# A change to a kernel

A Trainium2 kernel in Tile. Each change is traced through the code before it is run; then its result is given, and at the end why.

## The inputs

From the reference program:

~~~python
D_MODEL = 2048
BATCH = 1
SEQ = 256
DEPTH = 2
GRID_W = 64
CTX_LEN = 256
N_MLA_HEADS = 8
Q_RANK = 512
KV_RANK = 256
QK_NOPE = 128
QK_ROPE = 64
V_HEAD = 128
QK_HEAD = QK_NOPE + QK_ROPE
ATTN_SCALE = QK_HEAD ** -0.5
MLA_IN = Q_RANK + KV_RANK + QK_ROPE
MLA_OUT = N_MLA_HEADS * V_HEAD
Q_BLOCK = 128
ROPE_AXIS = QK_ROPE // 2
ROPE_FREQS = ROPE_AXIS // 2
ROPE_THETA = 10000.0
POOL_WIDTH = D_MODEL // 2
POOL_WINDOWS = (2, 4, 8, 16)
POOL_GROUPS = len(POOL_WINDOWS)
POOL_GROUP = POOL_WIDTH // POOL_GROUPS
IN_WIDTH = MLA_IN + POOL_WIDTH
EVEN_MIX_WIDTH = MLA_OUT + POOL_WIDTH
FOURIER_GROUPS = 4
FOURIER_GROUP = D_MODEL // FOURIER_GROUPS
D_FF = 4 * D_MODEL
EPS = 1e-6
N_EVEN = (DEPTH + 1) // 2
N_ODD = DEPTH // 2
kernel_name = 'hybrid_mla_pool_fourier_dit'
_drawn_inputs = setup_inputs
def setup_inputs(seed: int = 0) -> dict:
    key = jax.random.key(seed)
    ks = jax.random.split(key, 20)
    def nrm(k, shape, scale):
        return jax.random.normal(k, shape, jnp.float32) * scale
    return {
        'x': nrm(ks[0], (BATCH, SEQ, D_MODEL), 1.0),
        'c': nrm(ks[1], (BATCH, D_MODEL), 1.0),
        'ctx': nrm(ks[2], (BATCH, CTX_LEN, D_MODEL), 1.0),
        'c_ctx': nrm(ks[3], (D_MODEL,), 1.0),
        'w_mod': nrm(ks[4], (DEPTH, D_MODEL, 6 * D_MODEL), 0.5 * D_MODEL ** -0.5),
        'b_mod': nrm(ks[5], (DEPTH, 6 * D_MODEL), 0.02),
        'norm1': 1.0 + nrm(ks[6], (DEPTH, D_MODEL), 0.05),
        'norm2': 1.0 + nrm(ks[7], (DEPTH, D_MODEL), 0.05),
        'w_in': nrm(ks[8], (N_EVEN, D_MODEL, IN_WIDTH), D_MODEL ** -0.5),
        'q_norm': 1.0 + nrm(ks[9], (N_EVEN, Q_RANK), 0.05),
        'w_uq': nrm(ks[10], (N_EVEN, Q_RANK, N_MLA_HEADS * QK_HEAD), Q_RANK ** -0.5),
        'kv_norm': 1.0 + nrm(ks[11], (N_EVEN, KV_RANK), 0.05),
        'w_ukv': nrm(ks[12], (N_EVEN, KV_RANK, N_MLA_HEADS * (QK_NOPE + V_HEAD)), KV_RANK ** -0.5),
        'w_pool': nrm(ks[13], (N_EVEN, POOL_GROUPS, POOL_GROUP, POOL_GROUP), POOL_GROUP ** -0.5),
        'pool_scale': 1.0 + nrm(ks[14], (N_EVEN, POOL_WIDTH), 0.1),
        'w_out_even': nrm(ks[15], (N_EVEN, EVEN_MIX_WIDTH, D_MODEL), EVEN_MIX_WIDTH ** -0.5),
        'w_out_odd': nrm(ks[16], (N_ODD, D_MODEL, D_MODEL), D_MODEL ** -0.5),
        'w_mlp1': nrm(ks[17], (DEPTH, D_MODEL, D_FF), D_MODEL ** -0.5),
        'w_mlp2': nrm(ks[18], (DEPTH, D_FF, D_MODEL), D_FF ** -0.5),
        'final_norm': 1.0 + nrm(ks[19], (D_MODEL,), 0.05),
    }
def setup_inputs(seed=0):
    import zlib
    import numpy as np
    out = dict(_drawn_inputs(seed))
    spreads = {}
    factors = {'ctx': 5.174,
     'norm1': 3.855,
     'q_norm': 8.0,
     'w_uq': 2.997,
     'kv_norm': 8.0,
     'pool_scale': 2.755,
     'norm2': 4.68}
    for name, (base, spread) in spreads.items():
        noise = np.random.default_rng([zlib.crc32(name.encode()), seed]).standard_normal(out[name].shape)
        drawn = base * np.exp(spread * noise) if base else spread * noise
        out[name] = __import__('jax').numpy.asarray(drawn.astype(out[name].dtype))
    for name, factor in factors.items():
        out[name] = (out[name] * factor).astype(out[name].dtype)
    return out
~~~

## The kernel

This version passes the check below.

~~~python
import math
from contextlib import ExitStack
import numpy as np
import concourse.bass as bass
import concourse.tile as tile
from concourse import mybir
from concourse._compat import with_exitstack
F32 = mybir.dt.float32
F32R = mybir.dt.float32r
AF = mybir.ActivationFunctionType
ALU = mybir.AluOpType
AX = mybir.AxisListType
P = 128
T = 256
D = 2048
NB = D // P
DFF = 8192
NH = 8
NP = NH // 2
QR = 512
KVR = 256
EPS = 1e-6
SCALE = 192 ** -0.5
WINDOWS = (2, 4, 8, 16)
PLAIN = (2, 1, 1, 0)
LATE = 2
V_N1 = (0, 16)
V_N2 = (32, 48)
V_FN = 64
V_QN = 80
V_KN = 84
V_PS = 86
V_BM = (94, 190)
V_END = 286
@with_exitstack
def hybrid_dit(ctx: ExitStack, tc: tile.TileContext, xT, ctxT, c2, cb_in, vecs, wmod_s, wmod0, wmod1,
               w_q, w_kv, w_pl, w_uq, w_ukv, w_pool, w_oe, w_oo, w1, w2,
               rope, band, ident_in, sel_in, dftc, dftn, out):
    nc = tc.nc
    ctx.enter_context(tc.manual_schedule(engines={mybir.EngineType.SP, mybir.EngineType.PE}))
    cp = ctx.enter_context(tc.tile_pool(name="cp", bufs=1))
    wp = ctx.enter_context(tc.tile_pool(name="wp", bufs=6))
    hp = ctx.enter_context(tc.tile_pool(name="hp", bufs=5))
    ap = ctx.enter_context(tc.tile_pool(name="ap", bufs=40))
    sp = ctx.enter_context(tc.tile_pool(name="sp", bufs=8))
    sq = ctx.enter_context(tc.tile_pool(name="sq", bufs=2))
    tp = ctx.enter_context(tc.tile_pool(name="tp", bufs=4))
    pp = ctx.enter_context(tc.tile_pool(name="pp", bufs=8, space=bass.MemoryType.PSUM))
    def unit(name="u"):
        return ap.tile([P, 512], F32R, name=name, tag="a")
    def funit(name="fu"):
        return ap.tile([P, 512], F32, name=name, tag="a")
    def scr(name="s"):
        return sp.tile([P, T], F32, name=name, tag="s")
    def stat(name):
        return sq.tile([P, T], F32, name=name, tag="st")
    def bank(name="mm"):
        return pp.tile([P, 512], F32, name=name, tag="mm")
    def tiny(n, name="t"):
        return tp.tile([P, 16], F32, name=name, tag=name)[:, :n]
    def half(b, i):
        return b[:, i * T:(i + 1) * T]
    def mm(o, l, r, start, stop):
        nc.tensor.matmul(o, l, r, start=start, stop=stop, skip_group_check=True)
    todo = []
    pace = [0.0, 0.0]
    whole = set()
    def mod_vector(l, which, norm=None):
        src = wmod0[which - 2] if l == 0 else wmod1[which]
        for j in range(NB):
            todo.append((l, which, norm, j, src[j]))
    def mod_step():
        l, which, norm, j, src = todo.pop(0)
        w = wp.tile([P, 2048], F32, name="W", tag="W")
        nc.sync.dma_start(w, src)
        nc.vector.scalar_tensor_tensor(w, w, 1.0, cb, ALU.mult, ALU.mult,
                                       accum_out=mods[l][:, which, j:j + 1])
        if j == NB - 1:
            whole.add((l, which))
            v = mods[l][:, which]
            b = V_BM[l] + which * NB
            nc.vector.tensor_tensor(v, v, vec[:, b:b + NB], ALU.add)
            if norm is not None:
                scales(mods[l], which, norm)
    def mod_rest():
        while todo:
            mod_step()
        pace[1] = 0.0
    def load(src, n=2048):
        w = wp.tile([P, 2048], F32, name="W", tag="W")
        nc.sync.dma_start(w[:, :n], src)
        pace[1] += pace[0]
        while pace[1] >= 1 and todo:
            pace[1] -= 1
            mod_step()
        return w
    def split(w, lo, n, nn):
        h = hp.tile([P, 1024], F32R, name="H", tag="H")
        l = hp.tile([P, 1024], F32R, name="L", tag="L")
        nc.scalar.copy(h[:, :n], w[:, lo:lo + n])
        nc.vector.tensor_tensor(l[:, :n], w[:, lo:lo + n], h.bitcast(F32)[:, :n], ALU.subtract)
        return [(h[:, i:i + nn], l[:, i:i + nn]) for i in range(0, n, nn)]
    def split_act(u, src, n=T):
        nc.scalar.copy(u[:, :n], src)
        nc.vector.tensor_tensor(u[:, n:2 * n], src, u.bitcast(F32)[:, :n], ALU.subtract)
    def split_pair(h, l, src):
        nc.scalar.copy(h, src)
        nc.vector.tensor_tensor(l, src, h.bitcast(F32), ALU.subtract)
    def wide(ps, wts, j, acts, first, last):
        js = slice(j * P, (j + 1) * P)
        n = len(wts)
        for k, (h, l) in enumerate(wts):
            mm(ps, h[:, js], acts[k], first and k == 0, False)
            mm(ps[:, T:], l[:, js], acts[k][:, :T], False, last and k == n - 1)
    def narrow(o, wts, j, acts, first, last):
        js = slice(j * P, (j + 1) * P)
        n = len(wts)
        for k, (h, l) in enumerate(wts):
            mm(o, h[:, js], acts[k][:, :T], first and k == 0, False)
            mm(o, h[:, js], acts[k][:, T:], False, False)
            mm(o, l[:, js], acts[k][:, :T], False, last and k == n - 1)
    def plain(o, wts, j, acts, first, last):
        js = slice(j * P, (j + 1) * P)
        n = len(wts)
        for k, w in enumerate(wts):
            mm(o, w[:, js], acts[k], first and k == 0, last and k == n - 1)
    def linear(tiles, acts, evac, nb=4, slim=False, drain=False):
        if slim:
            banks = [bank() for _ in range(nb // 2)]
            ps = [half(banks[j // 2], j % 2) for j in range(nb)]
        else:
            ps = [bank() for _ in range(nb)]
        for i, (srcs, k0) in enumerate(tiles):
            for s, src in enumerate(srcs):
                w = load(src)
                final = i == len(tiles) - 1
                for k in (0, 2):
                    wts = split(w, k * 512, 1024, 512)
                    first, last = i == 0 and k == 0, final and k == 2
                    part = acts[k0 + k:k0 + k + 2]
                    if drain and final:
                        if k == 0:
                            held = wts
                            yield
                            continue
                        wts, part = held + wts, acts[k0:k0 + 4]
                    for j in range(4):
                        o = ps[4 * s + j]
                        if slim:
                            narrow(o, wts, j, part, first and j % 2 == 0, last and j % 2 == 1)
                        else:
                            wide(o, wts, j, part, first, last)
                        if last:
                            evac(4 * s + j, o)
                    yield
    def run(steps):
        for _ in steps:
            pass
    def weave(main, filler):
        for n in main:
            for _ in range(n):
                next(filler, None)
        run(filler)
    def sumsq(acc, src, first):
        if first:
            nc.scalar.square(acc, src)
        else:
            q = scr("q")
            nc.scalar.square(q, src)
            nc.vector.tensor_tensor(acc, acc, q, ALU.add)
    def token_sums(ps, src, n, first, last, nb=2):
        for b in range(nb):
            mm(ps[:, b:b + 1], src[:, b * P:(b + 1) * P], ones[n], first and b == 0, last and b == nb - 1)
    def rstd(ps, nb=2):
        v, s, r, a = (tiny(4, m)[:, :nb] for m in ("va", "sd", "rr", "nw"))
        nc.vector.tensor_scalar(v, ps[:, :nb], EPS, None, ALU.add)
        nc.scalar.activation(s, v, AF.Sqrt)
        nc.vector.reciprocal(r, s)
        nc.vector.tensor_tensor(a, r, r, ALU.mult)
        nc.vector.scalar_tensor_tensor(a, a, -0.5, v, ALU.mult, ALU.mult)
        nc.vector.scalar_tensor_tensor(r, a, 1.5, r, ALU.add, ALU.mult)
        return r
    def rstd_of(parts):
        ps = bank("var")
        for i, a in enumerate(parts):
            token_sums(ps, a, D, i == 0, i == len(parts) - 1)
        return rstd(ps)
    def spread(r, nb=2):
        o = bank("rb")
        for b in range(nb):
            d = scr("dg")[:, :P]
            nc.vector.tensor_scalar(d, ident, r[:, b:b + 1], None, ALU.mult)
            mm(o[:, b * P:(b + 1) * P], one, d, True, True)
        return o[:, :nb * P]
    def modulated(src, r, scol, bcol):
        u = unit("h")
        t = scr("xr")
        nc.vector.scalar_tensor_tensor(t, src, scol, r, ALU.mult, ALU.mult)
        nc.scalar.activation(u[:, :T], t, AF.Identity, bias=bcol)
        nc.vector.scalar_tensor_tensor(u[:, T:], t, bcol, u.bitcast(F32)[:, :T], ALU.add, ALU.subtract)
        return u
    def scales(m, which, norm, lo=0, n=NB):
        v = m[:, which, lo:lo + n]
        nc.vector.scalar_tensor_tensor(v, v, 1.0, vec[:, norm + lo:norm + lo + n], ALU.add, ALU.mult)
    def renorm(acc, l, wsc, wsh):
        assert (l, wsc) in whole and (l, wsh) in whole
        r = spread(rstd_of(acc))
        return [modulated(x[:, i], r, mods[l][:, wsc, i:i + 1], mods[l][:, wsh, i:i + 1]) for i in range(NB)]
    c2s = cp.tile([P, 32], F32, name="c2s")
    nc.sync.dma_start(c2s, c2)
    one = cp.tile([P, P], F32, name="one")
    nc.gpsimd.memset(one, 1.0)
    ones = {}
    for n in (D, QR, KVR):
        ones[n] = cp.tile([P, 1], F32, name=f"ones{n}")
        nc.gpsimd.memset(ones[n], 1.0 / n)
    vec = cp.tile([P, V_END], F32, name="vec")
    ident = cp.tile([P, P], F32, name="ident")
    sel = cp.tile([P, 2], F32, name="sel")
    cb = cp.tile([P, D], F32, name="cb")
    x = cp.tile([P, NB, T], F32, name="x")
    mods = [cp.tile([P, 6, NB], F32, name=f"mods{l}") for l in range(2)]
    cmod = cp.tile([P, 2, NB], F32, name="cmod")
    def column(i):
        return vec[:, i:i + 1]
    csil = cp.tile([P, 2, NB], F32, name="csil")
    nc.scalar.activation(csil.rearrange("p a b -> p (a b)"), c2s, AF.Silu)
    cstf = funit("cstf").rearrange("p (k s) -> p k s", s=32)
    nc.gpsimd.memset(cstf, 0.0)
    nc.vector.tensor_copy(cstf[:, :, 0], csil[:, 0])
    nc.vector.tensor_copy(cstf[:, :, 1], csil[:, 1])
    cst = [ap.tile([P, 4, P], F32R, name=f"cst{i}", tag="a") for i in range(4)]
    for i in range(4):
        nc.gpsimd.memset(cst[i].bitcast(F32), 0.0)
        for s in range(2):
            nc.scalar.copy(cst[i][:, :, s], csil[:, s, 4 * i:4 * i + 4])
            nc.vector.tensor_tensor(cst[i][:, :, 2 + s], csil[:, s, 4 * i:4 * i + 4],
                                    cst[i].bitcast(F32)[:, :, s], ALU.subtract)
    def start_tile(row, ng, which, kt):
        w = load(wmod_s[which * 4 + ng, kt])
        whole_ = PLAIN[ng]
        for lo in range(0, 4 - whole_, 2):
            n = min(2, 4 - whole_ - lo)
            for i, (h, l) in enumerate(split(w, lo * 512, n * 512, 512)):
                kb = lo + i
                mm(row, cst[kt][:, kb, :], h, kt == 0 and kb == 0, False)
                mm(row, cst[kt][:, kb, :], l, False, kt == 3 and kb == 3)
        for kb in range(4 - whole_, 4):
            mm(row[:32], cstf[:, 4 * kt + kb, :], w[:, kb * 512:(kb + 1) * 512], False, kt == 3 and kb == 3)
    def start_columns(row, ng, which):
        rs = funit("rows")
        nc.scalar.copy(rs, row)
        tr = bank("mtr")
        for j in range(4):
            mm(tr[:, 2 * j:2 * j + 2], rs[:, j * P:(j + 1) * P], sel, True, True)
        b = V_BM[0] + which * NB + 4 * ng
        trv = tr[:, :8].rearrange("p (j s) -> p j s", s=2)
        for m, s in ((mods[0], 0), (cmod, 1)):
            nc.vector.tensor_tensor(m[:, which, 4 * ng:4 * ng + 4], trv[:, :, s], vec[:, b:b + 4], ALU.add)
            if which == 1:
                scales(m, 1, V_N1[0], 4 * ng, 4)
    qa = [bank(f"qa{i}") for i in range(2)]
    ka = [bank(f"ka{i}") for i in range(3)]
    hx, hc, cx = [], [], []
    def latents(ng):
        wkv = load(w_kv[ng], 1536)
        wq = load(w_q[ng])
        for k in range(4 * ng, 4 * ng + 4):
            hc.append(modulated(cx[k // 2][:, k % 2], rc, cmod[:, 1, k:k + 1], cmod[:, 0, k:k + 1]))
            hx.append(modulated(x[:, k], rx, mods[0][:, 1, k:k + 1], mods[0][:, 0, k:k + 1]))
        for i in range(2):
            k0 = 4 * ng + 2 * i
            for n, (h, l) in enumerate(split(wkv, 768 * i, 768, 384)):
                k = k0 + n
                for j in range(3):
                    js = slice(j * P, (j + 1) * P)
                    for s, u in enumerate((hc[k], hx[k])):
                        o = half(ka[j], s)
                        mm(o, h[:, js], u[:, :T], k == 0 and s == 0, False)
                        mm(o, h[:, js], u[:, T:], False, False)
                        mm(o, l[:, js], u[:, :T], False, k == NB - 1 and s == 1)
            wts = split(wq, 1024 * i, 1024, 512)
            for j in range(4):
                narrow(half(qa[j // 2], j % 2), wts, j, hx[k0:k0 + 2], k0 == 0 and j % 2 == 0,
                       k0 == NB - 2 and j % 2 == 1)
            yield
    columns = lat = None
    for ng in range(4):
        for which in (1, 0):
            row = bank("mrow")
            for kt in range(4):
                start_tile(row, ng, which, kt)
                if ng == 0 and which == 1 and kt == 0:
                    nc.sync.dma_start(vec, vecs)
                    nc.sync.dma_start(sel, sel_in)
                    nc.sync.dma_start(ident, ident_in)
                if ng == 0 and which == 1 and kt == 3:
                    for i in range(4):
                        nc.sync.dma_start(x[:, 4 * i:4 * i + 4], xT[:, 4 * i:4 * i + 4])
                    for i in range(8):
                        cx.append(funit("cx").rearrange("p (a b) -> p a b", b=T))
                        nc.sync.dma_start(cx[i], ctxT[:, 2 * i:2 * i + 2])
                    accs = [stat("accx"), stat("accc")]
                    for i in range(NB):
                        sumsq(accs[0], x[:, i], i == 0)
                    for i in range(NB):
                        sumsq(accs[1], cx[i // 2][:, i % 2], i == 0)
                if columns and kt == 0:
                    start_columns(*columns)
                    columns = None
                if ng == 0 and which == 0 and kt == 1:
                    norms = [rstd_of([a]) for a in accs]
                if ng == 0 and which == 0 and kt == 3:
                    rxc = funit("rxc")
                    rx, rc = half(rxc, 0), half(rxc, 1)
                    nc.scalar.copy(rx, spread(norms[0]))
                    nc.scalar.copy(rc, spread(norms[1]))
                if ng > 0 and which == 1 and kt == 2:
                    lat = latents(ng - 1)
                    next(lat)
                if 0 < ng < 3 and which == 0 and kt == 1:
                    run(lat)
            columns = (row, ng, which)
    run(lat)
    start_columns(*columns)
    nc.sync.dma_start(cb, cb_in)
    nc.scalar.activation(cb, cb, AF.Silu)
    ropet = funit("ropet")
    nc.sync.dma_start(ropet.rearrange("p (a b) -> p a b", b=T), rope)
    bandt = [funit(f"band{i}") for i in range(4)]
    for i in range(4):
        nc.sync.dma_start(bandt[i], band[:, i])
    run(latents(3))
    mod_vector(0, 2)
    mod_vector(0, 4, V_N2[0])
    mod_vector(0, 3)
    pace[0] = 1.8
    mixed = []
    def residual(l, which, stats, slim=False):
        def at(ng):
            def evac(j, ps):
                i = 4 * ng + j
                assert (l, which) in whole
                g = mods[l][:, which, i:i + 1]
                if not slim:
                    t = scr("rt")
                    nc.scalar.mul(t, half(ps, 1), g)
                nc.vector.scalar_tensor_tensor(x[:, i], ps[:, :T], g, x[:, i], ALU.mult, ALU.add)
                if not slim:
                    nc.vector.tensor_tensor(x[:, i], x[:, i], t, ALU.add)
                if stats is not None and i < NB - LATE:
                    sumsq(stats[0], x[:, i], i == 0)
                elif stats is not None:
                    stats.append(scr("late"))
                    nc.scalar.square(stats[-1], x[:, i])
                if stats is not None and (l, which) == (1, 5):
                    nc.scalar.mul(x[:, i], x[:, i], column(V_FN + i))
            return evac
        return at
    def pooling():
        us = [[bank(f"pu{tb}{hf}") for hf in range(2)] for tb in range(2)]
        for kt in range(4):
            for hf in range(2):
                w = load(w_pl[hf, kt])
                for i in range(2):
                    for n, (h, l) in enumerate(split(w, 1024 * i, 1024, 512)):
                        k = 4 * kt + 2 * i + n
                        for tb in range(2):
                            ts, tl = slice(tb * P, (tb + 1) * P), slice(T + tb * P, T + (tb + 1) * P)
                            mm(us[tb][hf], hx[k][:, ts], h, k == 0, False)
                            mm(us[tb][hf], hx[k][:, ts], l, False, False)
                            mm(us[tb][hf], hx[k][:, tl], h, False, k == NB - 1)
                    yield
        ut = [[funit("ut") for hf in range(2)] for tb in range(2)]
        for hf in range(2):
            for tb in range(2):
                nc.scalar.copy(ut[tb][hf], us[tb][hf])
        yield
        pooled = []
        for g in range(4):
            ps = bank("pl")
            for j in range(2):
                fs = slice((g % 2) * T + j * P, (g % 2) * T + (j + 1) * P)
                for tb in range(2):
                    mm(half(ps, j), ut[tb][g // 2][:, fs], half(bandt[g], tb), j == 0 and tb == 0, j == 1 and tb == 1)
            pooled.append(funit("pl"))
            nc.scalar.copy(pooled[g], ps)
            if g % 2:
                yield
        w = load(w_pool)
        for g in range(4):
            ps = bank("po")
            for j in range(2):
                plain(half(ps, j), [w[:, k * 256:(k + 1) * 256] for k in (2 * g, 2 * g + 1)], j,
                      [half(pooled[g], 0), half(pooled[g], 1)], j == 0, j == 1)
            for j in range(2):
                u = unit("mx")
                sc, o = column(V_PS + 2 * g + j), half(ps, j)
                nc.scalar.mul(u[:, :T], o, sc)
                nc.vector.scalar_tensor_tensor(u[:, T:], o, sc, u.bitcast(F32)[:, :T], ALU.mult, ALU.subtract)
                mixed.append(u)
            if g % 2:
                yield
        for ng in range(4):
            yield from linear([((w_oe[ng, kt],), 4 * kt - 8) for kt in (2, 3)], mixed,
                              residual(0, 2, None, True)(ng), 4, True)
    attn = []
    def rotary(s):
        r = scr("rot")
        nc.vector.stream_shuffle(r, s, list(range(16, 32)) + list(range(16)))
        nc.vector.tensor_tensor(s, s, half(ropet, 0), ALU.mult)
        nc.vector.tensor_tensor(r, r, half(ropet, 1), ALU.mult)
        nc.vector.tensor_tensor(s, s, r, ALU.add)
    def attention():
        squares = []
        for b in ka[:2] + qa:
            squares.append(funit("lq"))
            nc.scalar.square(squares[-1], b)
        yield 1
        var = bank("var")
        for j in range(2):
            token_sums(var, squares[j], KVR, j == 0, j == 1, 4)
        sk = rstd(var, 4)
        var = bank("var")
        for j in range(4):
            token_sums(var, half(squares[2 + j // 2], j % 2), QR, j == 0, j == 3)
        sq_ = rstd(var)
        yield 1
        rk, rq = funit("rk"), scr("rq")
        nc.scalar.copy(rk, spread(sk, 4))
        nc.scalar.copy(rq, spread(sq_))
        kvh, kvl, ql = [], [], []
        for j in range(2):
            f = funit("kvf")
            nc.vector.scalar_tensor_tensor(f, ka[j], column(V_KN + j), rk, ALU.mult, ALU.mult)
            kvh.append(unit("kvh"))
            kvl.append(unit("kvl"))
            split_pair(kvh[j], kvl[j], f)
        for j in range(4):
            if j % 2 == 0:
                f = funit("ql")
            nc.vector.scalar_tensor_tensor(half(f, j % 2), half(qa[j // 2], j % 2), column(V_QN + j), rq,
                                           ALU.mult, ALU.mult)
            ql.append(half(f, j % 2))
        kr = funit("kr")
        nc.scalar.copy(kr, ka[2])
        rotary(half(kr, 1))
        yield 2
        def project(pr):
            w = load(w_ukv[pr], 1024)
            wkv = split(w, 0, 1024, 512)
            kn, vt = [], []
            for j in range(2):
                js = slice(j * P, (j + 1) * P)
                ps = bank("kn")
                for k in range(2):
                    h, l = wkv[k]
                    mm(ps, h[:, js], kvh[k], k == 0, False)
                    mm(ps, h[:, js], kvl[k], False, False)
                    mm(ps, l[:, js], kvh[k], False, k == 1)
                kn.append(funit("kn"))
                nc.scalar.copy(kn[j], ps)
            w = load(w_uq[pr], 1536)
            wuq = [w[:, k * 384:(k + 1) * 384] for k in range(4)]
            ps = bank("qr")
            plain(half(ps, 0), wuq, 2, ql, True, True)
            qr = funit("qr")
            nc.scalar.copy(half(qr, 0), half(ps, 0))
            rotary(half(qr, 0))
            ps = bank("qn")
            for j in range(2):
                plain(half(ps, j), wuq, j, ql, j == 0, j == 1)
            qn = funit("qn")
            nc.scalar.copy(qn, ps)
            for tb in range(2):
                ps = bank("v")
                for i in range(2):
                    ts = slice((2 * tb + i) * P, (2 * tb + i + 1) * P)
                    for k in range(2):
                        h, l = wkv[k]
                        mm(half(ps, i), kvh[k][:, ts], h[:, T:], k == 0 and i == 0, False)
                        mm(half(ps, i), kvl[k][:, ts], h[:, T:], False, False)
                        mm(half(ps, i), kvh[k][:, ts], l[:, T:], False, k == 1 and i == 1)
                vt.append(funit("v"))
                nc.scalar.copy(vt[tb], ps)
            return qn, qr, kn, vt
        def scores(head):
            (qn, qr, kn, vt), j = head
            rows = slice(j * 64, (j + 1) * 64)
            got = []
            for qb in range(2):
                ps = bank("sc")
                mm(ps, qn[:, j * T + qb * P:j * T + (qb + 1) * P], kn[j], True, False)
                mm(ps, qr[rows, qb * P:(qb + 1) * P], kr[rows], False, True)
                mx, sm, rs = tiny(1, "mx"), tiny(1, "sm"), tiny(1, "rc")
                nc.vector.reduce_max(mx, ps, axis=AX.X)
                nc.vector.tensor_scalar(mx, mx, -SCALE, None, ALU.mult)
                p = funit("p")
                nc.scalar.activation(p, ps, AF.Exp, bias=mx, scale=SCALE, accum_out=sm)
                nc.vector.reciprocal(rs, sm)
                nc.scalar.mul(p, p, rs)
                got.append(p)
            return got
        def turned(ps_):
            us = []
            for kk in range(2):
                tr = bank("tr")
                for i in range(2):
                    for qb in range(2):
                        kb = 2 * kk + i
                        nc.tensor.transpose(tr[:, i * T + qb * P:i * T + (qb + 1) * P],
                                            ps_[qb][:, kb * P:(kb + 1) * P], ident)
                us.append(funit("pu"))
                nc.scalar.copy(us[-1], tr)
            return us
        def values(head, us):
            (qn, qr, kn, vt), j = head
            ps = bank("pv")
            o = half(ps, 0)
            for kb in range(4):
                vs = slice((kb % 2) * T + j * P, (kb % 2) * T + (j + 1) * P)
                mm(o, vt[kb // 2][:, vs], half(us[kb // 2], kb % 2), kb == 0, kb == 3)
            a = unit("at")
            split_act(a, o)
            attn.append(a)
        pair = project(0)
        yield 1
        p = scores((pair, 0))
        yield 2
        for h in range(NH):
            us = turned(p)
            head = (pair, h % 2)
            if h < NH - 1:
                if h % 2:
                    pair = project(h // 2 + 1)
                    yield 1
                p = scores((pair, (h + 1) % 2))
            else:
                yield 1
            values(head, us)
            yield 2
    weave(attention(), pooling())
    acc = [stat("acc0")]
    for ng in range(4):
        run(linear([((w_oe[ng, kt],), 4 * kt) for kt in (0, 1)], attn, residual(0, 2, acc, True)(ng), 4, True, ng == 3))
    mod_rest()
    pace[0] = 0.0
    h = renorm(acc, 0, 4, 3)
    def mlp(l, h, acc, paces):
        count = [0]
        def paced(steps):
            for i, _ in enumerate(steps):
                if i % 2:
                    count[0] += 1
                    pace[0] = next(p for n, p in paces if count[0] < n)
        for ch in range(4):
            hid = []
            def evac(j, ps):
                b, s = scr("b"), scr("g")
                nc.scalar.copy(b, half(ps, 1))
                nc.vector.tensor_tensor(s, half(ps, 0), b, ALU.add)
                r, f = scr("rl"), scr("hd")
                nc.scalar.activation(r, s, AF.Relu)
                nc.scalar.square(f, r)
                u = unit("hid")
                split_act(u, f)
                hid.append(u)
            for ng in range(4):
                paced(linear([((w1[l, 4 * ch + ng, kt],), 4 * kt) for kt in range(4)], h, evac))
            for ng in range(4):
                end = ch == 3 and ng == 3
                paced(linear([((w2[l, ch, ng, kt],), 4 * kt) for kt in range(4)], hid,
                             residual(l, 5, acc if ch == 3 else None, end)(ng), 4, end, end))
    mod_vector(0, 5)
    mod_vector(1, 1, V_N1[1])
    mod_vector(1, 0)
    mod_vector(1, 2)
    mod_vector(1, 4, V_N2[1])
    mod_vector(1, 3)
    acc = [stat("acc1")]
    mlp(0, h, acc, ((4, 0.0), (16, 1.4), (120, 0.75), (999, 0.0)))
    wc = load(dftc)
    cw = []
    for i in range(4):
        cw.append((unit("ch"), unit("cl")))
        split_pair(*cw[i], wc[:, i * 512:(i + 1) * 512])
    wn = load(dftn, 1024)
    pos = []
    for i in range(4):
        pos.append(unit("pos"))
        split_act(pos[i], wn[:, i * T:(i + 1) * T])
    h = renorm(acc, 1, 1, 0)
    freq = []
    def channels(g):
        st = []
        for th in range(2):
            hs, ls = slice(th * P, (th + 1) * P), slice(T + th * P, T + (th + 1) * P)
            ps = bank("f1")
            for k in range(4):
                u = h[4 * g + k]
                wh, wl = cw[k]
                mm(ps, u[:, hs], wh, k == 0, False)
                mm(ps, u[:, hs], wl, False, False)
                mm(ps, u[:, ls], wh, False, k == 3)
            ah = hp.tile([P, 640], F32R, name="ah", tag="H")
            al = hp.tile([P, 640], F32R, name="al", tag="L")
            nc.scalar.copy(ah[:, :512], ps)
            nc.scalar.copy(ah[:, 513:640], ps[:, 1:P])
            nc.scalar.copy(ah[:, 512:513], ps[:, 256:257])
            nc.vector.tensor_tensor(al[:, :512], ps, ah.bitcast(F32)[:, :512], ALU.subtract)
            nc.vector.tensor_copy(al[:, 513:640], al.bitcast(F32)[:, 1:P])
            nc.vector.tensor_copy(al[:, 512:513], al.bitcast(F32)[:, 256:257])
            nc.vector.memset(ah.bitcast(F32)[:, 256:257], 0.0)
            nc.vector.memset(al.bitcast(F32)[:, 256:257], 0.0)
            st.append((ah, al))
        return st
    def positions(st):
        def part(o, lo, which, first):
            for th in range(2):
                ah, al = st[th]
                u = pos[2 * which + th]
                ls = slice(lo, lo + P)
                mm(o, ah[:, ls], u[:, :T], first and th == 0, False)
                mm(o, ah[:, ls], u[:, T:], False, False)
                mm(o, al[:, ls], u[:, :T], False, th == 1)
        p0, p1, pm = bank("p0"), bank("p1"), bank("pm")
        part(half(p0, 0), 0, 0, True)
        part(half(p0, 1), 256, 1, False)
        part(half(pm, 0), 512, 0, True)
        part(half(p1, 0), 128, 0, True)
        part(half(p1, 1), 384, 1, False)
        q0, q1 = scr("q0"), scr("q1")
        nc.scalar.copy(q0, half(p0, 1))
        nc.scalar.copy(q1, half(p1, 1))
        for a, b, op in ((p0, q0, ALU.subtract), (p1, q1, ALU.subtract), (pm, q0, ALU.add), (p1, q1, ALU.add)):
            f = scr("ff")
            nc.vector.tensor_tensor(f, half(a, 0), b, op)
            freq.append(unit("fr"))
            split_act(freq[-1], f)
    st = channels(0)
    for g in range(1, 4):
        nx = channels(g)
        positions(st)
        st = nx
    acc = [stat("acc2")]
    for ng in range(4):
        steps = linear([((w_oo[ng, kt],), 4 * kt) for kt in range(4)], freq, residual(1, 2, acc, ng == 3)(ng),
                       4, ng == 3, ng == 3)
        if ng == 0:
            for _ in range(4):
                next(steps)
            positions(st)
        run(steps)
    mod_rest()
    h = renorm(acc, 1, 4, 3)
    mod_vector(1, 5)
    acc = [stat("acc3")]
    mlp(1, h, acc, ((4, 0.0), (999, 1.4)))
    r = spread(rstd_of(acc))
    for i in range(0, NB, 2):
        o = funit("o").rearrange("p (a b) -> p a b", b=T)
        nc.vector.tensor_tensor(o, x[:, i:i + 2], r[:, None, :].to_broadcast([P, 2, T]), ALU.mult)
        nc.sync.dma_start(out[:, i:i + 2], o)
def _cols(v):
    return v.reshape(-1, P).T
def _pack(w, nn=512, nk=4):
    k, n = w.shape
    t = w.reshape(k // (P * nk), nk, P, n // nn, nn).transpose(3, 0, 2, 1, 4)
    return np.ascontiguousarray(t).reshape(n // nn, k // (P * nk), P, nk * nn)
def _tables():
    n = np.arange(T)
    inv = 10000.0 ** (-2.0 * np.arange(16) / 32)
    inv = inv.astype(np.float32)
    ang = np.concatenate([np.tile((n // 64)[:, None].astype(np.float32) * inv, (1, 2)),
                          np.tile((n % 64)[:, None].astype(np.float32) * inv, (1, 2))], 1)
    sign = np.tile(np.repeat([-1.0, 1.0], 16), 2)
    rope = np.stack([np.tile(np.cos(ang).T, (2, 1)), np.tile((np.sin(ang) * sign).T, (2, 1))], 1)
    band = []
    for w in WINDOWS:
        lo, hi = np.clip(n - w // 2, 0, T), np.clip(n + w // 2, 0, T)
        m = ((n[:, None] >= lo) & (n[:, None] < hi)) / (hi - lo) - np.eye(T)
        band.append(m.reshape(2, P, T).transpose(1, 0, 2).reshape(P, 2 * T))
    band = np.stack(band, 1)
    c = np.arange(512)[:, None].astype(np.float64)
    k = np.arange(512)[None]
    dft = np.where(k <= 256, np.cos(2 * np.pi * ((c * k) % 512) / 512),
                   np.sin(2 * np.pi * ((c * (k - 256)) % 512) / 512))
    dftc = dft.reshape(4, P, 512).transpose(1, 0, 2).reshape(P, 2048)
    a = 2 * np.pi * (np.outer(n, n) % T) / T
    s = 1.0 / math.sqrt(T * 512)
    dftn = np.stack([np.cos(a) * s, np.sin(a) * s]).reshape(2, 2, P, T).transpose(2, 0, 1, 3).reshape(P, 1024)
    sel = np.zeros((P, 2))
    sel[:4] = [[1, 0], [0, 1], [1, 0], [0, 1]]
    return [np.ascontiguousarray(t, dtype=np.float32) for t in (rope, band, np.eye(P), sel, dftc, dftn)]
def _layout(x, c, ctx, c_ctx, w_mod, b_mod, norm1, norm2, w_in, q_norm, w_uq, kv_norm, w_ukv,
            w_pool, pool_scale, w_out_even, w_out_odd, w_mlp1, w_mlp2, final_norm):
    a = {}
    a["xT"] = x[0].T.reshape(NB, P, T).transpose(1, 0, 2)
    a["ctxT"] = ctx[0].T.reshape(NB, P, T).transpose(1, 0, 2)
    a["c2"] = np.concatenate([_cols(c[0]), _cols(c_ctx)], 1)
    a["cb"] = np.broadcast_to(c, (P, D))
    a["vecs"] = np.concatenate([_cols(v) for v in (
        norm1[0], norm1[1], norm2[0], norm2[1], final_norm, q_norm[0], kv_norm[0], pool_scale[0],
        b_mod[0], b_mod[1])], 1)
    a["wmod_s"] = _pack(w_mod[0][:, :2 * D])
    a["wmod0"] = w_mod[0][:, 2 * D:].T.reshape(4, NB, P, D)
    a["wmod1"] = w_mod[1].T.reshape(6, NB, P, D)
    wi = w_in[0]
    a["w_q"] = _pack(wi[:, :512])[0]
    a["w_kv"] = _pack(np.concatenate([wi[:, 512:832], wi[:, 768:832]], 1), 384)[0]
    a["w_pl"] = _pack(wi[:, 832:])
    uq = w_uq[0].reshape(QR, NP, 2, 192)
    uq = np.concatenate([uq[..., :128].reshape(QR, NP, 256), uq[..., 128:].reshape(QR, NP, 128)], 2)
    a["w_uq"] = _pack(uq.reshape(QR, NP * 384), 384)[:, 0]
    ukv = w_ukv[0].reshape(KVR, NP, 2, 2, 128).transpose(0, 1, 3, 2, 4).reshape(KVR, NP * 512)
    a["w_ukv"] = _pack(ukv, 512, 2)[:, 0]
    a["w_pool"] = w_pool[0].reshape(8, P, 256).transpose(1, 0, 2).reshape(P, 2048)
    a["w_oe"] = _pack(w_out_even[0])
    f = np.arange(P)
    perm = np.concatenate([g * 512 + np.concatenate([f, P + f, np.where(f == 0, 256, 512 - f), 384 - f])
                           for g in range(4)])
    a["w_oo"] = _pack(w_out_odd[0][perm])
    a["w1"] = np.stack([_pack(w_mlp1[l]) for l in range(2)])
    a["w2"] = np.stack([np.stack([_pack(w_mlp2[l][i * D:(i + 1) * D]) for i in range(4)]) for l in range(2)])
    for name, t in zip(("rope", "band", "ident", "sel", "dftc", "dftn"), _tables()):
        a[name] = t
    return {n: np.ascontiguousarray(t) for n, t in a.items()}
def kernel(**inputs):
    import concourse.bacc as _bacc
    from concourse.bass_utils import run_bass_kernel_spmd as _run
    arrays = _layout(**{n: np.asarray(t) for n, t in inputs.items()})
    nc = _bacc.Bacc("TRN2", target_bir_lowering=False, num_devices=1)
    args = [nc.dram_tensor(f"in_{n}", t.shape, mybir.dt.from_np(t.dtype), kind="ExternalInput").ap()
            for n, t in arrays.items()]
    args.append(nc.dram_tensor("out_t", (P, NB, T), F32, kind="ExternalOutput").ap())
    with tile.TileContext(nc) as tc:
        hybrid_dit(tc, *args)
    r = _run(nc, [{f"in_{n}": t for n, t in arrays.items()}], core_ids=[0])
    got = r.results[0]["out_t"].reshape(P, NB, T)
    return np.ascontiguousarray(got.transpose(1, 0, 2).reshape(D, T).T).reshape(1, T, D)
~~~

## The check

Each version is built for the chip and then run in the instruction-level simulator with its race detector on. The run must end, and the outputs must be finite and agree with the reference within bounds. A version can fail by a data race, a semaphore race, a deadlock, NaN or inf, wrong values, a read of memory that it has not written, or a refusal by the build. The simulator fills memory that was never written with NaN and refuses most reads of bytes that still belong to an earlier tile. Tile gives a tile its slot at its first write; tiles of one tag take their slots in the order in which the code first writes them, while other ready work may be reordered; a deadlock over slots is found when the kernel is built.

## Change 1, to the kernel above

~~~diff
--- before.py
+++ after.py
@@ -657,7 +657,7 @@
     acc = [stat("acc3")]
     mlp(1, h, acc, ((4, 0.0), (999, 1.4)))
     r = spread(rstd_of(acc))
-    for i in range(0, NB, 2):
+    for i in range(0, NB, 4):
         o = funit("o").rearrange("p (a b) -> p a b", b=T)
         nc.vector.tensor_tensor(o, x[:, i:i + 2], r[:, None, :].to_broadcast([P, 2, T]), ALU.mult)
         nc.sync.dma_start(out[:, i:i + 2], o)
~~~

### Trace

1. The diff has one hunk. In the final output loop, `range(0, NB, 2)` becomes `range(0, NB, 4)`. It touches the trip count, the tag "a" tiles named `o` (pool `ap`, 40 slots), the slices `x[:, i:i + 2]`, and the DRAM destination `out[:, i:i + 2]`. The body lines are unchanged.

2. Trips before the change: NB = D // P = 16, so i = 0, 2, 4, 6, 8, 10, 12, 14, which is eight trips. Each stores two of the sixteen blocks, and together they cover blocks 0..15. Trips after the change: i = 0, 4, 8, 12, which is four trips. First trip, i = 0: reads `x[:, 0:2]`, writes `out[:, 0:2]`. Middle trip, i = 8: reads `x[:, 8:10]`, writes `out[:, 8:10]`. Last trip, i = 12: reads `x[:, 12:14]`, writes `out[:, 12:14]`. Blocks 2, 3, 6, 7, 10, 11, 14 and 15 get no store from this loop.

3. Is the slice width still two, or does it follow the step? The tile is `funit("o").rearrange("p (a b) -> p a b", b=T)`: 512 fp32 columns, so a = 2 and b = 256. The multiply reads `x[:, i:i + 2]`, shape [128, 2, 256], and `r[:, None, :].to_broadcast([P, 2, T])`, the same shape. The DMA moves [128, 2, 256]. The width is fixed at two, so shapes agree and no operand is out of bounds (the highest block index is 13). The build has nothing to refuse here.

4. Does any other line write `out`? In `hybrid_dit` the name `out` occurs in the signature and in `nc.sync.dma_start(out[:, i:i + 2], o)` only. Every other DMA goes into an SBUF tile: `w`, `c2s`, `vec`, `sel`, `ident`, `x`, `cx[i]`, `cb`, `ropet`, `bandt`. Hence the eight skipped blocks of `out_t` are never written by the kernel.

5. What does the host read? `r.results[0]["out_t"].reshape(P, NB, T)` takes all sixteen blocks, then `transpose(1, 0, 2).reshape(D, T).T`. Block i becomes features 128·i to 128·i + 127. Features 256..511, 768..1023, 1280..1535 and 1792..2047 come from unwritten DRAM: 1024 of 2048 features for all 256 tokens, half of the result.

6. What value do those bytes hold? `nc.dram_tensor("out_t", ..., kind="ExternalOutput")` gives no initial contents. The printed host code does not pass a buffer for it either; the input dict holds only `in_` names. The check states that the simulator fills memory that was never written with NaN. If this includes the output tensor, the skipped blocks come back as NaN and the finite test fails. If the runner hands back a zeroed buffer, they would be finite and wrong, since the reference there is a normalised activation times `final_norm` of order one. The Trainium skill does not say how an output tensor starts. The stated fill rule favours NaN.

7. Could it be reported as a read of unwritten memory? No instruction on the chip reads `out`; only the host fetches it after the run. A read check inside the simulator therefore has no instruction to stop at, and the defect surfaces when outputs are compared or tested for finiteness.

8. Slots and ordering: four `o` tiles take slots of tag "a" instead of eight, out of 40, so demand only falls. Each `o` is written by one VectorE multiply and read by one SP DMA, and Tile supplies the semaphore between them. `r` is the PSUM bank from `spread`, read by VectorE as the single PSUM input, with `x` in SBUF; that meets the limit of one PSUM tensor input. Removing four multiplies and four stores removes their waits with them, and no later instruction consumed the removed tiles. The stores hit disjoint DRAM ranges, so they cannot collide. No deadlock or race arises.

9. Are the written blocks right? `x` for i = 0, 1, 4, 5, 8, 9, 12, 13 was multiplied by `column(V_FN + i)` in `residual` and by `r` here, unchanged. Those values stay correct, which does not help the missing half.

10. Weighing: the missing stores are certain on every schedule, and nothing fails earlier in the build or during execution. The version is expected to run to the end and return an output with half its blocks unwritten. By the NaN fill rule these are NaN, so the finiteness check is forecast to fail first; finite wrong values are the second possibility if the output starts zeroed.

Verdict before the run: it produces NaN or inf (chance of passing: 1 in 100).

### Result

The version produced NaN or inf.

~~~text
output 0 (1, 256, 2048): relative error nan (under 2e-2 is asked for); farthest at (0, 0, 256): nan for 0.11730709671974182; 262144 of 524288 elements are not finite
~~~

## Trying a fix

Steps 2 and 4 found this fault: the loop steps by 4 while each trip stores two blocks. The message's farthest index, feature 256, starts skipped block 2, and 262144 of 524288 elements are its eight blocks. A repair that keeps the step of 4 must store four blocks per trip.

~~~diff
--- before.py
+++ after.py
@@ -659,7 +659,8 @@
     r = spread(rstd_of(acc))
     for i in range(0, NB, 4):
-        o = funit("o").rearrange("p (a b) -> p a b", b=T)
-        nc.vector.tensor_tensor(o, x[:, i:i + 2], r[:, None, :].to_broadcast([P, 2, T]), ALU.mult)
-        nc.sync.dma_start(out[:, i:i + 2], o)
+        w = wp.tile([P, 2048], F32, name="W", tag="W")
+        o = w[:, :4 * T].rearrange("p (a b) -> p a b", b=T)
+        nc.vector.tensor_tensor(o, x[:, i:i + 4], r[:, None, :].to_broadcast([P, 4, T]), ALU.mult)
+        nc.sync.dma_start(out[:, i:i + 4], o)
 def _cols(v):
     return v.reshape(-1, P).T
~~~

Four trips of four blocks cover all sixteen. A tile of tag "W" has 2048 columns, so the 1024 needed fit without enlarging any slot; a tag "a" tile has only 512. The new risk is the wait for a "W" slot, but every weight tile is already used by then and each store reads only columns its multiply wrote. The broadcast of `r` keeps its form with a larger count, so a pass is very likely. Chance of passing: 96 in 100.

The patched version passed the check.

The run confirms that the patched version passes in the simulator; it was not run on a chip. The patch cures the fault and keeps the step of 4: four trips now store four blocks each. Two tag "a" tiles per trip, one for each pair of blocks, would be another place to mend.

## Why change 1 failed

The rule that decides is that the slices stored by the loop must together cover every block of the output, joined with the check's statement that memory never written is filled with NaN. Before the change the step and the width of the one stored slice were both two, so every block had its store. The values are leftover fill; no arithmetic on the chip produced them.

A chip would be harmed too (not run): the code issues no store for half the result, whatever those DRAM bytes happen to hold.

The trace in hindsight. The forecast was right. Step 2 decided it with the trips 0, 4, 8, 12 and the list of eight unstored blocks, and step 4 closed the way out by finding no other writer of `out`. Both hold.

Step 6 left open how the output tensor starts and leaned on the stated fill rule. The result settles it: the unwritten output came back non-finite. Step 7's expectation also held, since the report is an output comparison and not a refused read. The patched version passed once the width matched the step, which bears out steps 2 and 4.

To carry over. When a change alters the step of a loop that stores the output, check it against the width of the slice in the body and list the blocks covered. A step of 4 with `i:i + 2` leaves half of the output unwritten.
